# A change to a kernel

A Trainium2 kernel in raw Bass. Each change is traced through the code before it is run; then its result is given, and at the end why.

## The inputs

From the reference program:

~~~python
D_MODEL = 2048
BATCH = 1
SEQ = 512
DEPTH = 1
CTX_LEN = 256
GRID_W = 64
ROPE_BASE = 10000.0
EPS = 1e-6
NEG = -1e30
BLOCK = 128
MLA_HEADS = 8
MLA_NOPE = 128
MLA_ROPE = 64
MLA_V = 128
MLA_Q_RANK = 512
MLA_KV_RANK = 512
MLA_WIDTH = MLA_HEADS * MLA_V
SWA_HEADS = 16
SWA_KV_HEADS = 4
SWA_GROUP = SWA_HEADS // SWA_KV_HEADS
SWA_HEAD_DIM = 64
SWA_WIDTH = SWA_HEADS * SWA_HEAD_DIM
SWA_KV_WIDTH = SWA_KV_HEADS * SWA_HEAD_DIM
WINDOW = 128
IN_SPLITS = (MLA_Q_RANK, MLA_KV_RANK, MLA_ROPE, MLA_WIDTH,
             SWA_WIDTH, SWA_KV_WIDTH, SWA_KV_WIDTH, SWA_WIDTH,
             D_MODEL, D_MODEL)
IN_WIDTH = 512 + 512 + 64 + 1024 + 1024 + 256 + 256 + 1024 + 2 * D_MODEL
kernel_name = "hybrid_mla_swa_sink_gated_dit_block"
_drawn_inputs = setup_inputs
def setup_inputs(seed: int = 0) -> dict:
    key = jax.random.key(seed)
    ks = jax.random.split(key, 20)
    D = D_MODEL
    def nrm(k, shape, fan_in):
        return jax.random.normal(k, shape, jnp.float32) * (fan_in ** -0.5)
    return {
        "x": jax.random.normal(ks[0], (BATCH, SEQ, D), jnp.float32),
        "c": jax.random.normal(ks[1], (BATCH, D), jnp.float32),
        "ctx": jax.random.normal(ks[2], (BATCH, CTX_LEN, D), jnp.float32),
        "c_ctx": jax.random.normal(ks[3], (D,), jnp.float32),
        "w_ada": nrm(ks[4], (DEPTH, D, 3 * D), D),
        "b_ada": 0.02 * jax.random.normal(ks[5], (DEPTH, 3 * D), jnp.float32),
        "norm_g": 1.0 + 0.02 * jax.random.normal(ks[6], (DEPTH, D), jnp.float32),
        "w_in": nrm(ks[7], (DEPTH, D, IN_WIDTH), D),
        "b_in": 0.02 * jax.random.normal(ks[8], (DEPTH, IN_WIDTH), jnp.float32),
        "q_norm_g": 1.0 + 0.02 * jax.random.normal(ks[9], (DEPTH, MLA_Q_RANK), jnp.float32),
        "kv_norm_g": 1.0 + 0.02 * jax.random.normal(ks[10], (DEPTH, MLA_KV_RANK), jnp.float32),
        "w_uq": nrm(ks[11], (DEPTH, MLA_Q_RANK, MLA_HEADS * (MLA_NOPE + MLA_ROPE)), MLA_Q_RANK),
        "w_ukv": nrm(ks[12], (DEPTH, MLA_KV_RANK, MLA_HEADS * (MLA_NOPE + MLA_V)), MLA_KV_RANK),
        "sink": jax.random.normal(ks[13], (DEPTH, SWA_HEADS), jnp.float32),
        "w_branch_a": nrm(ks[14], (DEPTH, MLA_WIDTH, D), MLA_WIDTH),
        "w_branch_b": nrm(ks[15], (DEPTH, SWA_WIDTH, D), SWA_WIDTH),
        "w_out": nrm(ks[16], (DEPTH, D, D), D),
        "final_g": 1.0 + 0.02 * jax.random.normal(ks[17], (D,), jnp.float32),
    }
def setup_inputs(seed=0):
    import zlib
    import numpy as np
    out = dict(_drawn_inputs(seed))
    spreads = {}
    factors = {'b_ada': 5.177,
     'norm_g': 8.0,
     'b_in': 7.587,
     'q_norm_g': 8.0,
     'kv_norm_g': 8.0,
     'sink': 8.0,
     'final_g': 2.826}
    for name, (base, spread) in spreads.items():
        noise = np.random.default_rng([zlib.crc32(name.encode()), seed]).standard_normal(out[name].shape)
        drawn = base * np.exp(spread * noise) if base else spread * noise
        out[name] = __import__('jax').numpy.asarray(drawn.astype(out[name].dtype))
    for name, factor in factors.items():
        out[name] = (out[name] * factor).astype(out[name].dtype)
    return out
~~~

## The kernel

This version passes the check below. Parts that the changes do not touch are left out, as marked.

~~~python
import concourse.bass as bass
from concourse import mybir
from contextlib import ExitStack
F32 = mybir.dt.float32
F32R = mybir.dt.float32r
ALU = mybir.AluOpType
ACT = mybir.ActivationFunctionType
AX = mybir.AxisListType
P = 128
D = 2048
SEQ, CTX = 512, 256
TOK = SEQ + CTX
# ... lines 13 to 17 left out
MLA_HEADS, NOPE, ROPE = 8, 128, 64
MLA_SCALE = float(NOPE + ROPE) ** -0.5
SWA_HEADS, KV_GROUPS, HD = 16, 4, 64
GROUP = SWA_HEADS // KV_GROUPS
SWA_SCALE = float(HD) ** -0.5
QB = SEQ // P
# ... lines 24 to 33 left out
U_MLA = U_SWA + KV_GROUPS * 8 - 4
U_MG = U_MLA + MLA_HEADS * 4
U_OUT = U_MG + KT * 6
U_END = U_OUT + 32
B_SWA, B_MLA, B_MG = 13, 13 + 16, 13 + 16 + 8
B_END = B_MG + 32
# ... lines 40 to 57 left out
def build(nc, xT_d, x_d, cT_d, gate_w_d, pair_d, b_adaT_d, b_gate_d, norm_gT_d, stream_d, biasT_d, qn_gT_d, kvn_gT_d,
          sink_d, final_g_d, cos_d, sin_d, rot_d, ident_d, masks_d, out_d):
    es = ExitStack()
    with es:
        base = (nc.sbuf_base + 63) // 64 * 64
        KB = 1024
        def at(name, off_kb, shape, dt=F32):
            return nc.alloc_sbuf_tensor_at(name, shape, dt, offset=base + int(off_kb * KB))
# ... lines 66 to 74 left out
        cos = at("cos", 96, [P, SEQ])
        sin = at("sin", 98, [P, SEQ])
# ... lines 77 to 82 left out
        D0 = 105
        bias = small[:, 0:B_END]
# ... lines 85 to 118 left out
        kpe_lo = at("kpe_lo", D0 + 23, [P, TOK], F32R)
        ks_f = at("ks_f", D0 + 26, [P, 2, TOK])
        vT_f = at("vT_f", D0 + 32, [P, 2, TOK])
        kraw = at("kraw", D0 + 38, [P, 2, TOK])
        krot = at("krot", D0 + 44, [P, SEQ])
        nsq_kv = at("nsq_kv", D0 + 46, [P, RT, TOK])
        nsq_q = at("nsq_q", D0 + 58, [P, RT, SEQ])
        nrstd = at("nrstd", D0 + 46, [P, 2, TOK])
        q_st = at("q_st", D0 + 38, [P, GROUP, SEQ], F32R)
        k_hi2 = at("k_hi2", D0 + 46, [P, TOK], F32R)
        k_lo2 = at("k_lo2", D0 + 49, [P, TOK], F32R)
        v_st = at("v_st", D0 + 52, [P, QB + CB, P], F32R)
# ... lines 131 to 137 stand in the diff
        qf2 = at("qf2", D0 + 94.25, [P, 2, SEQ])
        gate_e = at("gate_e", D0 + 80.25, [P, SEQ])
        qt = at("qt", D0 + 98.25, [P, SEQ])
        o_low = at("o_low", D0 + 100.25, [64, SEQ])
        qn_hi = at("qn_hi", D0 + 0, [P, SEQ], F32R)
        qn_lo = at("qn_lo", D0 + 2, [P, SEQ], F32R)
        qr_st = at("qr_st", D0 + 4, [P, SEQ], F32R)
        kn_hi = at("kn_hi", D0 + 6, [P, TOK], F32R)
        kn_lo = at("kn_lo", D0 + 9, [P, TOK], F32R)
        v_hi = at("v_hi", D0 + 12, [P, QB + CB, P], F32R)
        v_lo = at("v_lo", D0 + 15, [P, QB + CB, P], F32R)
        qrf = at("qrf", D0 + 18, [64, SEQ])
# ... lines 150 to 155 left out
        prob = at("prob", D0 + 96, [P, 2, TOK])
        a_gate = at("a_gate", D0 + 90, [P, SEQ])
# ... lines 158 to 176 left out
        ps = es.enter_context(nc.psum_tensor("ps", [P, 8, 512], F32))
# ... lines 178 to 182 left out
        w_hi_done, w_lo_done, w_used = sems("w_hi_done w_lo_done w_used")
# ... lines 184 to 193 left out
        swa_q_out, swa_q_rotated, swa_q_step, swa_q_mixed, swa_q_hi, swa_q_lo = sems("swa_q_out swa_q_rotated swa_q_step swa_q_mixed swa_q_hi swa_q_lo")
# ... lines 195 to 197 left out
        swa_gate_z, swa_gate_exp, swa_gate_step, swa_gated, swa_gated_hi, swa_gated_lo, swa_spilled = sems(
            "swa_gate_z swa_gate_exp swa_gate_step swa_gated swa_gated_hi swa_gated_lo swa_spilled")
        mla_v_proj, mla_qr_proj = sem("mla_v_proj"), sem("mla_qr_proj")
        mla_qk_hi, mla_qk_lo, mla_qr_out, mla_q_rotated, mla_q_step, mla_q_mixed, mla_qr_hi, mla_qr_lo = sems(
            "mla_qk_hi mla_qk_lo mla_qr_out mla_q_rotated mla_q_step mla_q_mixed mla_qr_hi mla_qr_lo")
# ... lines 203 to 205 left out
        mla_gate_z, mla_gate_exp, mla_gate_step, mla_free, mla_gated_hi, mla_gated_lo, mla_spilled = sems(
            "mla_gate_z mla_gate_exp mla_gate_step mla_free mla_gated_hi mla_gated_lo mla_spilled")
# ... lines 208 to 223 left out
        def _(sp):
# ... lines 225 to 227 left out
            consts = [(pair, pair_d), (b_ada, b_adaT_d), (norm_g, norm_gT_d), (bias, biasT_d), (qn_g, qn_gT_d),
                      (kvn_g, kvn_gT_d), (sink, sink_d), (ident[:, :], ident_d), (rot[:, :], rot_d),
                      (masks_f[:, :, :], masks_d), (cos[:, :], cos_d), (sin[:, :], sin_d)]
            for dst, src in consts:
                sp.dma_start(dst, src).then_inc(const_in, 16)
            def load(u, s):
                sp.wait_ge(w_lo_done, u - (RAWS - 1))
                sp.dma_start(raw[:, s, :], (stream_d[u] if isinstance(u, int) else stream_d[bass.ds(u, 1)].rearrange("u p n -> (u p) n"))).then_inc(raw_full[s], 16)
# ... lines 236 to 250 left out
            for g in range(KV_GROUPS):
# ... lines 252 to 258 left out
            with sp.Fori(0, MLA_HEADS - 1) as h:
                head_loads(h, range(4))
                spill(spill_a[bass.ds(h, 1)], a_stage[:, :, :], mla_gated_hi, mla_gated_lo, h + 1, mla_spilled)
            head_loads(MLA_HEADS - 1, range(3))
            sp.wait_ge(swa_spilled, 9 * 16)
            sp.wait_ge(w_used, U_MG - 2)
# ... lines 265 to 270 left out
            def merge_loads(r):
                for j in range(4):
                    for i in range(6):
                        if i < 4:
                            n = r * 16 + (4 * j + i)
                            sp.wait_ge(g_lo_done, n + 1)
                            sp.dma_start(g_w[:, :], gate_w_d[n] if isinstance(n, int) else
                                         gate_w_d[bass.ds(n, 1)].rearrange("u p n -> (u p) n")).then_inc(gate_w_in, 16)
# ... lines 279 to 286 left out
                sp.dma_start(spill_gate[r] if isinstance(r, int) else spill_gate[bass.ds(r, 1)].rearrange("c v n -> (c v) n"),
# ... lines 288 to 291 left out
            sp.wait_ge(w_used, U_OUT - 1)
# ... lines 293 to 296 left out
            sp.wait_ge(w_used, U_OUT)
# ... lines 298 to 308 left out
        def _(g):
            def split_lo(u, s, w):
                g.wait_ge(w_hi_done, u + 1)
                g.tensor_tensor(w_lo[:, w, :], raw[:, s, :], w_hi[:, w, :].bitcast(F32), ALU.subtract).then_inc(w_lo_done, 1)
            g.wait_ge(x_rstd, 1)
            for i in range(4):
                for k in range(4 * i, 4 * i + 4):
                    g.tensor_tensor(xT[:, k, :], xT[:, k, :], rstd[:, :], ALU.mult).then_inc(x_normed, 1)
                g.wait_ge(scale_made, i + 1)
                for k in range(4 * i, 4 * i + 4):
                    g.wait_ge(x_normed, k + 1)
                    for v, c in ((0, slice(0, SEQ)), (1, slice(SEQ, TOK))):
                        ins = g.tensor_scalar(xT[:, k, c], xT[:, k, c], scale1[:, k, v:v + 1], shift[:, k, v:v + 1], ALU.mult, ALU.add)
                    ins.then_inc(h_made, 1)
            g.wait_ge(w_lo_done, U_Z)
# ... lines 324 to 329 left out
        def _(pe):
            mm = nc.tensor.matmul
            PASS = ((w_hi, 0), (w_hi, 1), (w_lo, 0))
            def ada_unit(u, a, bank):
                pe.wait_ge(w_lo_done, u + 1)
# ... lines 335 to 338 left out
                ins.then_inc(w_used, 1)
# ... lines 340 to 346 left out
            def proj(w, kts, lat, ctx, k0=0, parts=None):
                for k in kts:
                    kk = k - k0
                    for n, (wt, lo) in enumerate(PASS):
                        wk = (parts[wt is w_lo] if parts else wt[:, w, :])[:, kk * P:kk * P + P]
                        st, sp_ = k == 0 and n == 0, k == KT - 1 and n == 2
                        ins = mm(lat, wk, (h_lo if lo else h_hi)[:, k, :], start=st, stop=sp_)
                        if ctx is not None:
                            ins = mm(ctx, wk, (hc_lo if lo else hc_hi)[:, k, :], start=st, stop=sp_)
                return ins
            def proj_tile(u, par, lat, ctx):
                for half in range(2):
                    pe.wait_ge(w_lo_done, u + half + 1)
                    proj((par + half) % WS, range(half * 8, half * 8 + 8), lat, ctx, half * 8).then_inc(w_used, 1)
            pe.wait_ge(silu_ready, 1)
            for n in range(CHUNKS):
# ... lines 363 to 379 left out
                if i >= 0:
                    u = early_unit(i)
                    pe.wait_ge(w_lo_done, u + 1)
                    if i == EARLY - 1:
                        pe.wait_ge(ada_row_ready, CHUNKS - 1)
                    for k in range(8):
# ... lines 386 to 389 left out
                        ins = proj(0, [k], *z_out(i), 0, w_parts(u))
                    ins.then_inc(w_used, 1)
            for t in range(EARLY):
                pe.wait_ge(w_lo_done, U_S + t + 1)
                for k in range(8, KT):
                    if t == 0:
                        pe.wait_ge(h_ready, k + 1)
                    ins = proj(t % WS, [k], *z_out(t), 8)
                ins.then_inc(w_used, 1)
# ... lines 399 to 442 left out
            def swa_scores(g, s):
# ... lines 444 to 449 left out
                elif s == 0:
                    pe.wait_ge(swa_q_lo, g * 4 + 2)
# ... lines 452 to 454 left out
                if s == 3 * GROUP:
                    pe.wait_ge(swa_q_lo, g * 4 + 4)
# ... lines 457 to 467 left out
            def swa_filler(g, s):
                shares = 2 if g < KV_GROUPS - 1 else 4
                f, part = s // shares, s % shares
                u = U_SWA + 8 * g + f
                if part == 0:
                    pe.wait_ge(w_lo_done, u + 1)
                    if f in (2, 4) and g < KV_GROUPS - 1:
# ... lines 475 to 479 left out
                ks = range((f % 2) * 8 + part * (8 // shares), (f % 2) * 8 + (part + 1) * (8 // shares))
                ins = proj(u % WS, ks, ps[:, 7, :], None, (f % 2) * 8)
                if part == shares - 1:
                    ins.then_inc(w_used, 1)
# ... lines 484 to 502 left out
            for g in range(KV_GROUPS):
                last = g == KV_GROUPS - 1
                for s in range(16):
# ... lines 506 to 508 left out
                    if s in ROTATE and not last:
# ... lines 510 to 513 left out
                    if s % GROUP == 0 and g + s:
                        blk = g * QB + s // GROUP - 1
                        if blk % QB in (1, 2) and not last:
# ... lines 517 to 519 left out
                    if s == 15 and not last:
                        swa_scores(g + 1, 0)
            swa_values(KV_GROUPS - 1, QB - 1)
# ... lines 523 to 539 left out
            def mla_transpose(h, s):
                tb = two_banks(4)
                pe.wait_ge(mla_prob, h * QB + (s + 1))
                if s >= 1:
                    pe.wait_ge(mla_pT_lo, h * QB + s)
                for k in range(QB + CB):
                    ins = nc.tensor.transpose(tb[:, k * P:k * P + P], prob[:, s % 2, k * P:k * P + P], ident[:, :])
                ins.then_inc(mla_pT, 1)
            lat, cx = slice(0, SEQ), slice(SEQ, TOK)
            pe.wait_ge(n_lo, RT)
            pe.wait_ge(swa_gate_z, 8)
            with pe.Fori(0, MLA_HEADS) as h:
                u0 = U_MLA
                def kv_proj(c0, b):
                    return mla_proj(0, 0, [
                        (ps[:, b, :], c0, lambda k: ckv_hi[:, k, lat], lambda k: ckv_lo[:, k, lat]),
# ... lines 556 to 566 stand in the diff
                    for p, (vv, pt) in enumerate(((v_hi, pt_hi), (v_lo, pt_hi), (v_hi, pt_lo))):
                        if p != 1:
                            pe.wait_ge(mla_pT_lo if p else mla_pT_hi, h * QB + (2 * half + 2))
                        for k in range(QB + CB):
                            ins = mm(ps[:, 6, cols], vv[:, k, :], pt[:, k, cols], start=p == 0 and k == 0,
                                     stop=p == 2 and k == QB + CB - 1)
                    return ins
                pe.wait_ge(w_lo_done, h * 4 + (u0 + 1))
                kv_proj(P, 2).then_inc(mla_v_proj, 1)
                kv_proj(0, 0).then_inc(w_used, 1)
                pe.wait_ge(mla_v_out, h + 1)
                for k in range(QB + CB):
                    ins = nc.tensor.transpose(two_banks(4)[:, k * P:k * P + P], prob[:, 0, k * P:k * P + P], ident[:, :])
                ins.then_inc(mla_v_T, 1)
                pe.wait_ge(mla_free, h + 1)
                pe.wait_ge(swa_out_free, 17)
                pe.wait_ge(n_lo, 2 * RT)
                pe.wait_ge(w_lo_done, h * 4 + (u0 + 2))
                q_proj(P, 6).then_inc(mla_qr_proj, 1)
                pe.wait_ge(mla_v_lo, h + 1)
# ... lines 587 to 602 stand in the diff
                pe.wait_ge(gate_row_ready, r + 1)
                for j in range(4):
                    u0 = U_MG + 6 * j
                    b0 = 4 * (j % 2)
                    def gate_tile(i):
                        k = 4 * j + i
                        pe.wait_ge(g_lo_done, r * 16 + (k + 2))
                        mm(ps[0:2, 6, :], silu_r[:, k, 0:2], g_hi[:, :], start=k == 0, stop=False)
                        mm(ps[0:2, 6, :], silu_r[:, k, 0:2], g_lo[:, :], start=False, stop=k == KT - 1).then_inc(g_used, 1)
                    pe.wait_ge(mg_free, r * 4 + (j + 1))
                    for i in range(4):
                        pe.wait_ge(w_lo_done, r * 24 + (u0 + i + 1))
                        proj(i % 2, range(i % 2 * 8, i % 2 * 8 + 8), ps[:, b0 + i // 2, :], None, i % 2 * 8).then_inc(w_used, 1)
                        gate_tile(i)
                    pe.wait_ge(mg_free, r * 4 + (j + 2))
                    for i, x in enumerate((B, A)):
                        pe.wait_ge((b_in, a_in)[i], (32, 8 * 16)[i])
                        pe.wait_ge(w_lo_done, r * 24 + (u0 + 4 + i + 1))
# ... lines 621 to 624 left out
                        ins.then_inc(w_used, 1)
# ... lines 626 to 629 left out
            with pe.Fori(0, 2) as r:
                for par in range(2):
                    if par:
                        pe.wait_ge(gate_ready, 4)
                    for c in range(8):
                        pe.wait_ge(w_lo_done, U_OUT + par * 8 + c + 1 + r * 16)
# ... lines 636 to 648 left out
                        ins.then_inc(w_used, 1)
        @block.scalar
        def _(act):
            def split_hi(c, off=0, per=0):
                if per == 0:
                    act.wait_ge(raw_full[c % RAWS], (c // RAWS + 1) * 16)
                    if w_slot(c)[1] > 0:
                        act.wait_ge(w_used, w_slot(c)[1])
                    act.copy(w_parts(c)[0], raw[:, c % RAWS, :]).then_inc(w_hi_done, 1)
                else:
                    act.wait_ge(raw_full[c % RAWS], (off * (per // RAWS) + (c // RAWS + 1)) * 16)
                    act.wait_ge(w_used, off * per + (c - 1))
                    act.copy(w_hi[:, c % WS, :], raw[:, c % RAWS, :]).then_inc(w_hi_done, 1)
            def biased(dst, src, b):
                return act.activation(dst, src, ACT.Identity, bias=b)
            act.wait_ge(c_in, 16)
            act.activation(silu_e, cT, ACT.Exp, scale=-1.0).then_inc(silu_exp, 1)
            split_hi(0)
# ... lines 667 to 669 left out
            def row_out(n):
                act.wait_ge(w_used, chunk_unit(n) + 8)
# ... lines 672 to 679 left out
            for u in range(1, U_S + 1):
                split_hi(u)
# ... lines 682 to 689 left out
                if u == U_ROOT:
                    act.wait_ge(sq_added, KT)
                    act.wait_ge(const_made, 1)
                    act.activation(rstd[:, 0:SEQ], ps[:, 6, :], ACT.Sqrt, scale=1.0 / D, bias=eps_c)
                    act.activation(rstd[:, SEQ:TOK], ps[:, 7, 0:CTX], ACT.Sqrt, scale=1.0 / D, bias=eps_c).then_inc(x_root, 1)
# ... lines 695 to 701 left out
            split_hi(U_S + 1)
            h_hi_of(14)
            h_hi_of(15)
            def z_tile_out(t, used):
                lat, ctx = z_out(t)
                i = t // 2
                act.wait_ge(w_used, used)
                if t % 2:
                    biased(cq[:, i, :], lat, bias[:, t:t + 1]).then_inc(z_bank_free, 1)
                else:
                    biased(ckv[:, i, 0:SEQ], lat, bias[:, t:t + 1]).then_inc(z_bank_free, 1)
                    biased(ckv[:, i, SEQ:TOK], ctx, bias[:, t:t + 1]).then_inc(z_bank_free, 1)
            act.wait_ge(h_ready, KT)
            for t in range(EARLY):
                split_hi(U_S + t + 2)
                z_tile_out(t, U_S + t + 1)
            for t in range(EARLY, 8):
                u = U_Z + 2 * (t - EARLY)
                split_hi(u + 2)
                z_tile_out(t, u + 2)
                split_hi(u + 3)
            def rank_roots():
                act.wait_ge(n_sum, 1)
                for row, cols, src in ((0, slice(0, SEQ), ps[:, 5, :]), (0, slice(SEQ, TOK), ps[:, 6, 0:CTX]), (1, slice(0, SEQ), ps[:, 7, :])):
                    act.activation(nrstd[:, row, cols], src, ACT.Sqrt, scale=1.0 / RANK, bias=eps_c).then_inc(n_root, 1)
            for t in range(5):
                u = U_REST + 2 * t
                split_hi(u + 2)
                act.wait_ge(w_used, u + 2)
# ... lines 731 to 734 left out
                biased(kraw[:, t % 2, 0:SEQ], ps[:, t % 2, :], bias[:, 8 + t:9 + t])
                biased(kraw[:, t % 2, SEQ:TOK], ps[:, 2 + t % 2, 0:CTX], bias[:, 8 + t:9 + t]).then_inc(z_rest_out, 1)
                split_hi(u + 3)
# ... lines 738 to 746 left out
            split_hi(U_Q + 2)
            act.wait_ge(w_used, U_Q + 2)
            biased(qf2[:, 0, :], ps[:, 7, :], bias[:, B_SWA:B_SWA + 1]).then_inc(swa_q_out, 1)
            act.wait_ge(v_T_ready, 2)
            act.copy(vT_f[:, 1, :], two_banks(5)[:, 0:TOK]).then_inc(v_T_out, 1)
            split_hi(U_Q + 3)
            split_hi(U_Q + 4)
            act.wait_ge(w_used, U_Q + 4)
            biased(qf2[:, 1, :], ps[:, 4, :], bias[:, B_SWA + 1:B_SWA + 2]).then_inc(swa_q_out, 1)
            split_hi(U_Q + 5)
            act.wait_ge(n_scaled, 2 * RT)
            def swa_softmax(g, s):
# ... lines 759 to 762 left out
                    act.wait_ge(swa_pT, n - 1)
                act.activation(sprob[:, s % 2, 0:wn], two_banks(2 * (s % 2))[:, 769 - wn:769], ACT.Exp,
                               bias=neg_max[:, s % 2:s % 2 + 1], scale=SWA_SCALE,
                               accum_out=row_sum[:, s % 2:s % 2 + 1]).then_inc(swa_exp, 1)
            def swa_keys(g, part):
                kr = ks_f[64 * (g % 2):64 * (g % 2) + 64, g // 2, K_PARTS[part]]
                act.copy(k_hi2[0:64, K_PARTS[part]], kr)
                act.copy(k_hi2[64:P, K_PARTS[part]], kr).then_inc(swa_k_hi, 1)
            def swa_queries(g, part, j):
                n, c = 4 * g + 2 * part + j, Q_PARTS[part]
                act.wait_ge(swa_q_mixed, 2 * g + j + 1)
                act.copy(q_st[0:64, 2 * j, c], qf2[0:64, j, c])
# ... lines 775 to 782 stand in the diff
                act.copy(o_low[:, :], ps[64:P, 6, :]).then_inc(swa_out_low, 1)
            def swa_values_hi(g):
# ... lines 785 to 798 stand in the diff
                act.wait_ge(swa_spilled, (2 * g + j + 1) * 16)
                act.copy(s_stage[:, 0, :], b_T[:, j, :]).then_inc(swa_gated_hi, 1)
            for part in (0, 1):
                swa_keys(0, part)
            for j in range(2):
                swa_queries(0, 0, j)
            swa_softmax(0, 0)
            swa_keys(0, 2)
            for j in range(2):
                swa_queries(0, 1, j)
            swa_values_hi(0)
            for g in range(KV_GROUPS):
                last = g == KV_GROUPS - 1
                shares = 4 if last else 2
                for s in range(16):
# ... lines 814 to 817 left out
                    elif not last:
                        swa_keys(g + 1, 1)
                    if s % shares == shares - 1:
                        split_hi(U_SWA + 8 * g + s // shares + 2)
                        if s in (3, 7) and not last:
                            j = s // 4
                            act.wait_ge(w_used, U_SWA + 8 * g + 2 * j + 2)
                            if j == 0:
                                act.wait_ge(swa_q_lo, 4 * g + 4)
                            c = B_SWA + 4 * (g + 1) + j
                            biased(qf2[:, j, :], ps[:, 7, :], bias[:, c:c + 1]).then_inc(swa_q_out, 1)
# ... lines 829 to 834 left out
                    if s == 15 and not last:
# ... lines 836 to 839 left out
                    if s in (13, 14) and not last:
# ... lines 841 to 847 left out
                    if last and 4 <= s < 4 + RT:
                        act.wait_ge(swa_v_lo, KV_GROUPS)
                        act.wait_ge(swa_k_lo, 3 * KV_GROUPS)
                        act.copy(ckv_hi[:, s - 4, :], ckv[:, s - 4, :]).then_inc(n_hi, 1)
                    if s == (7 if last else 11):
# ... lines 853 to 855 left out
            swa_out_low_of(KV_GROUPS * QB - 1)
            for k in range(RT):
                act.copy(cq_hi[:, k, :], cq[:, k, :]).then_inc(n_hi, 1)
            swa_gated_hi_of(3, 0)
            swa_gated_hi_of(3, 1)
            act.wait_ge(n_lo, 2 * RT)
            def mla_softmax(h, s):
                act.wait_ge(mla_negmax, h * QB + (s + 1))
                if s >= 2:
                    act.wait_ge(mla_pT, h * QB + (s - 1))
                act.activation(prob[:, s % 2, :], two_banks(2 * (s % 2))[:, 0:TOK], ACT.Exp,
                               bias=neg_max[:, s % 2:s % 2 + 1], scale=MLA_SCALE,
                               accum_out=row_sum[:, s % 2:s % 2 + 1]).then_inc(mla_exp, 1)
# ... lines 869 to 886 stand in the diff
                        mla_softmax(h, s + 1)
                    if s % 2 == 0:
# ... lines 889 to 897 stand in the diff
            act.wait_ge(mla_spilled, 9 * 16)
            act.wait_ge(nbias_made, 1)
            with act.Fori(0, 4) as r:
                for j in range(4):
                    u0 = U_MG + 6 * j
                    def gate_hi(i):
                        k = 4 * j + i
                        act.wait_ge(gate_w_in, (r * 16 + (k + 1)) * 16)
                        act.wait_ge(g_used, r * 16 + k) if k else act.wait_ge(gate_row_ready, r + 1)
                        act.copy(g_hi[:, :], g_w[:, :]).then_inc(g_hi_done, 1)
                    gate_hi(0)
                    split_hi(u0 + 2, r, 24)
                    gate_hi(1)
                    for i, sg in enumerate((sg_a, sg_b)):
                        act.wait_ge(w_used, r * 24 + (u0 + 2 * i + 2))
                        if i == 0:
                            act.wait_ge(mg_free, r * 4 + (j + 2))
                        else:
                            split_hi(u0 + 5, r, 24)
                        act.activation(sg[:, :], ps[:, 4 * (j % 2) + i, :], ACT.Exp, scale=-1.0,
                                       bias=nbias[:, bass.ds(r * 8 + (B_MG + 2 * j + i), 1)]).then_inc(mg_exp, 1)
                        if i == 0:
                            split_hi(u0 + 3, r, 24)
                            gate_hi(2)
                            split_hi(u0 + 4, r, 24)
# ... lines 923 to 927 left out
                    split_hi(u0 + 6, r, 24)
                    split_hi(u0 + 7, r, 24)
            act.wait_ge(w_used, U_OUT)
# ... lines 931 to 933 left out
            def out_chunk(r, par, last):
                for c in range(8):
                    if not (last and c >= 6):
                        split_hi(U_OUT + par * 8 + c + 2, r, 16)
                for t in range(QB):
# ... lines 939 to 943 left out
                    act.activation(y_sq[:, :], y[:, t, (2 * r + par) * 512:(2 * r + par) * 512 + 512], ACT.Square,
                                   accum_out=sumsq[:, (slice(col, col + 1) if isinstance(col, int) else bass.ds(col, 1))]).then_inc(o_squared, 1)
# ... lines 946 to 950 left out
            act.activation(tok_ms, tok_ms, ACT.Sqrt, scale=1.0 / D, bias=eps_c).then_inc(o_root, 1)
        @block.vector
        def _(dve):
            tt, ts, stt = dve.tensor_tensor, dve.tensor_scalar, dve.scalar_tensor_tensor
# ... lines 955 to 960 left out
            dve.memset(row_inv, 0.0).then_inc(mla_free, 1)
# ... lines 962 to 968 left out
            ts(silu_e, silu_e, 1.0, None, ALU.add).then_inc(silu_step, 1)
            dve.wait_ge(silu_step, 1)
            dve.reciprocal(silu_e, silu_e).then_inc(silu_step, 1)
            dve.wait_ge(silu_step, 2)
            tt(silu_c, silu_e, cT, ALU.mult).then_inc(silu_step, 1)
# ... lines 974 to 977 left out
            def split_lo(u):
                dve.wait_ge(w_hi_done, u + 1)
                tt(w_parts(u)[1], raw[:, u % RAWS, :], f(w_parts(u)[0]), ALU.subtract).then_inc(w_lo_done, 1)
            def column_out(n):
                part, cols = n % 2, slice(4 * (n // 2), 4 * (n // 2) + 4)
                dve.wait_ge(ada_col_ready, n + 1)
                tt((shift, scale1)[part][:, cols, :], ps[:, 2, 0:8].rearrange("p (f v) -> p f v", v=2),
                   b_ada[:, KT * part + cols.start:KT * part + cols.stop, :], ALU.add).then_inc(ada_col_out, 1)
                if part:
                    dve.wait_ge(ada_col_out, n + 1)
                    stt(scale1[:, cols, :], scale1[:, cols, :], 1.0, norm_g[:, cols, :], ALU.add, ALU.mult).then_inc(scale_made, 1)
# ... lines 989 to 993 left out
            for u in range(U_S):
                split_lo(u)
                if u == chunk_unit(1) + 2:
                    dve.wait_ge(const_in, 12 * 16)
                    ts(nbias, bias, -1.0, None, ALU.mult)
                    ts(sink8, sink, 1.0 / SWA_SCALE, None, ALU.mult).then_inc(nbias_made, 1)
                if u in column_after:
                    column_out(column_after[u])
                if u == U_ROOT:
                    dve.wait_ge(x_root, 1)
                    dve.reciprocal(rstd[:, :], rstd[:, :]).then_inc(x_rstd, 1)
# ... lines 1005 to 1013 left out
            for k in range(RT):
                tt(nsq_kv[:, k, :], ckv[:, k, :], ckv[:, k, :], ALU.mult).then_inc(n_sq, 1)
                tt(nsq_q[:, k, :], cq[:, k, :], cq[:, k, :], ALU.mult).then_inc(n_sq, 1)
            for t in range(3):
# ... lines 1018 to 1020 left out
                tt(krot[0:m, :], ps[0:m, 4, :], sin[0:m, :], ALU.mult).then_inc(k_step, 1)
                if t >= 1:
                    dve.tensor_copy(ks_f[:, t - 1, SEQ:TOK], kraw[:, t % 2, SEQ:TOK])
                tt(dst, kraw[0:m, t % 2, 0:SEQ], cos[0:m, :], ALU.mult).then_inc(k_step, 1)
                dve.wait_ge(k_step, 2 * t + 2)
                tt(dst, dst, krot[0:m, :], ALU.add).then_inc(k_roped, 1)
# ... lines 1027 to 1032 left out
            dve.reciprocal(nrstd[:, 0, :], nrstd[:, 0, :]).then_inc(n_rstd, 1)
            dve.reciprocal(nrstd[:, 1, 0:SEQ], nrstd[:, 1, 0:SEQ]).then_inc(n_rstd, 1)
            dve.wait_ge(n_rstd, 2)
            for k in range(RT):
                stt(ckv[:, k, :], ckv[:, k, :], kvn_g[:, k:k + 1], nrstd[:, 0, :], ALU.mult, ALU.mult).then_inc(n_scaled, 1)
                stt(cq[:, k, :], cq[:, k, :], qn_g[:, k:k + 1], nrstd[:, 1, 0:SEQ], ALU.mult, ALU.mult).then_inc(n_scaled, 1)
            def row_max(n, s, src, scores, max_done, negmax_done, scale):
# ... lines 1040 to 1042 left out
                ts(neg_max[:, s:s + 1], neg_raw[:, s:s + 1], scale, None, ALU.mult).then_inc(negmax_done, 1)
            def normalise(n, s, p, exp_done, inv_done, prob_done):
                dve.wait_ge(exp_done, n)
                dve.reciprocal(row_inv[:, s:s + 1], row_sum[:, s:s + 1]).then_inc(inv_done, 1)
                dve.wait_ge(inv_done, n)
                ts(p, p, row_inv[:, s:s + 1], None, ALU.mult).then_inc(prob_done, 1)
# ... lines 1049 to 1053 left out
            def sigmoid_of(e, n, step):
                ts(e, e, 1.0, None, ALU.add).then_inc(step, 1)
                dve.wait_ge(step, n + 1)
                dve.reciprocal(e, e).then_inc(step, 1)
                dve.wait_ge(step, n + 2)
            def swa_rope(n):
# ... lines 1060 to 1063 left out
                tt(qt[:, :], ps[:, (5 + j if n < 2 else 6), :], sin[:, :], ALU.mult)
                tt(qf2[:, j, :], qf2[:, j, :], cos[:, :], ALU.mult).then_inc(swa_q_step, 1)
                dve.wait_ge(swa_q_step, n + 1)
                tt(qf2[:, j, :], qf2[:, j, :], qt[:, :], ALU.add).then_inc(swa_q_mixed, 1)
            def swa_keys_lo(g, part):
                rows, c = slice(64 * (g % 2), 64 * (g % 2) + 64), K_PARTS[part]
                dve.wait_ge(swa_k_hi, 3 * g + part + 1)
                tt(k_lo2[0:64, c], ks_f[rows, g // 2, c], f(k_hi2[rows, c]), ALU.subtract)
                tt(k_lo2[64:P, c], ks_f[rows, g // 2, c], f(k_hi2[rows, c]), ALU.subtract).then_inc(swa_k_lo, 1)
            def swa_queries_lo(g, part, j):
                c = Q_PARTS[part]
                dve.wait_ge(swa_q_hi, 4 * g + 2 * part + j + 1)
                dve.wait_ge(swa_q_mixed, 2 * g + j + 1)
                tt(q_st[64:P, 2 * j, c], qf2[0:64, j, c], f(q_st[0:64, 2 * j, c]), ALU.subtract)
                tt(q_st[64:P, 2 * j + 1, c], qf2[64:P, j, c], f(q_hiT[64:P, c]), ALU.subtract).then_inc(swa_q_lo, 1)
            def swa_block_out(blk):
                g, b = blk // QB, blk % QB
                dve.wait_ge(swa_out_low, blk + 1)
                if g and b == 0:
                    dve.wait_ge(swa_gated_lo, 2 * g)
                for odd in range(2):
                    ins = tt(b_T[64 * odd:64 * odd + 64, :, b * P:b * P + P],
                             ps[0:64, 6, :].rearrange("p (j o n) -> p j o n", o=2, n=P)[:, :, odd, :],
                             o_low[:, :].rearrange("p (j o n) -> p j o n", o=2, n=P)[:, :, odd, :], ALU.add)
                ins.then_inc(swa_out_free, 1)
# ... lines 1089 to 1099 stand in the diff
                dve.wait_ge(swa_out_free, g * 4 + 5)
                tt(b_T[:, j, :], b_T[:, j, :], s_gate[:, j, :], ALU.mult).then_inc(swa_gated, 1)
            def swa_gated_lo_of(g, j):
                dve.wait_ge(swa_gated_hi, 2 * g + j + 1)
                tt(s_stage[:, 1, :], b_T[:, j, :], f(s_stage[:, 0, :]), ALU.subtract).then_inc(swa_gated_lo, 1)
            swa_rope(0)
            swa_rope(1)
            for part in (0, 1):
                swa_keys_lo(0, part)
            for j in range(2):
                swa_queries_lo(0, 0, j)
            swa_unit(0, 0)
# ... lines 1112 to 1115 left out
            for g in range(KV_GROUPS):
                last = g == KV_GROUPS - 1
                for s in range(16):
# ... lines 1119 to 1122 left out
                    elif not last:
                        swa_keys_lo(g + 1, 1)
                    if s in ((7, 15) if last else (11, 15)):
                        j = int(s == 15)
                        c = B_SWA + 4 * g + 2 + j
                        u = U_SWA + 8 * g + (0 if last else 4) + 2 * j + 2
                        dve.wait_ge(w_used, u)
                        ts(s_gate[:, j, :], ps[:, 7, :], bias[:, c:c + 1], None, ALU.add).then_inc(swa_gate_z, 1)
                    if n == 0 and g * 4 + b >= 1:
                        swa_block_out(g * 4 + b - 1)
                        if s == 0:
                            swa_values_lo(g)
                    dve.wait_ge(swa_pT_hi, g * 16 + s + 1)
                    tt(spt_lo[:, 0:nb, n, :], two_banks(4)[:, 0:nb * P].rearrange("p (k n) -> p k n", n=P),
                       f(spt_hi[:, 0:nb, n, :]), ALU.subtract).then_inc(swa_pT_lo, 1)
                    if s == 15 and not last:
                        swa_unit(g + 1, 0)
                        swa_keys_lo(g + 1, 2)
                        for j in range(2):
                            swa_queries_lo(g + 1, 1, j)
# ... lines 1143 to 1157 stand in the diff
                        swa_queries_lo(g + 1, 0, s - 13)
            for k in range(RT):
                dve.wait_ge(n_hi, k + 1)
                tt(ckv_lo[:, k, :], ckv[:, k, :], f(ckv_hi[:, k, :]), ALU.subtract).then_inc(n_lo, 1)
            swa_block_out(KV_GROUPS * QB - 1)
            for k in range(RT):
                dve.wait_ge(n_hi, RT + k + 1)
                tt(cq_lo[:, k, :], cq[:, k, :], f(cq_hi[:, k, :]), ALU.subtract).then_inc(n_lo, 1)
            swa_gate_of(3, 1)
            for j in range(2):
                swa_gated_of(3, j)
            for j in range(2):
                swa_gated_lo_of(3, j)
            dve.wait_ge(swa_spilled, 9 * 16)
            def mla_unit(h, s):
                n = h * QB + (s + 1)
                row_max(n, s % 2, two_banks(2 * (s % 2))[:, 0:TOK], mla_s, mla_max, mla_negmax, MLA_SCALE)
# ... lines 1175 to 1204 stand in the diff
                dve.wait_ge(mla_gate_step, h * 3 + 3)
                dve.wait_ge(mla_out, h + 1)
                tt(a_gate[:, :], ps[:, 6, :], a_gate[:, :], ALU.mult).then_inc(mla_free, 1)
                dve.wait_ge(mla_gated_hi, h + 1)
                tt(a_stage[:, 1, :], a_gate[:, :], f(a_stage[:, 0, :]), ALU.subtract).then_inc(mla_gated_lo, 1)
                dve.wait_ge(mla_gated_lo, h + 1)
            with dve.Fori(0, 4) as r:
                for j in range(4):
                    def gate_lo(i):
                        k = 4 * j + i
                        dve.wait_ge(g_hi_done, r * 16 + (k + 1))
                        tt(g_lo[:, :], g_w[:, :], f(g_hi[:, :]), ALU.subtract).then_inc(g_lo_done, 1)
                    gate_lo(0)
                    gate_lo(1)
                    for i, sg in enumerate((sg_a, sg_b)):
# ... lines 1220 to 1223 left out
                        sigmoid_of(sg[:, :], (r * 8 + (2 * j + i)) * 2, mg_step)
                    for i, sg in ((1, sg_b), (0, sg_a)):
                        dve.wait_ge(mg_step, r * 16 + (4 * j + 2 * i + 2))
                        dve.wait_ge(w_used, r * 24 + (U_MG + 6 * j + 6 - i))
                        tt(sg[:, :], sg[:, :], ps[:, 2 + i, :], ALU.mult).then_inc(mg_mixed, 1)
                    dve.wait_ge(mg_mixed, r * 8 + (2 * j + 2))
                    tt(m_f[:, bass.ds(r * 4 + j, 1), :].rearrange("p a n -> p (a n)"), sg_a[:, :], sg_b[:, :], ALU.add).then_inc(mg_free, 1)
# ... lines 1231 to 1236 left out
            for c in range(4):
                dve.wait_ge(gate_bc_sum, c + 1)
                gc = gate_bc[:, c * 512:c * 512 + 512]
                tt(gc, gc, ps[:, 4 + c, :], ALU.add).then_inc(gate_ready, 1)
# ... lines 1241 to 1244 left out
            with dve.Fori(0, 2) as r:
                for par in range(2):
                    cc = bass.ds(r * 1024 + par * 512, 512)
                    dve.wait_ge(w_used, r * 16 + (U_OUT + par * 8 + 8))
                    for t in range(QB):
                        n = (r * 2 + par) * QB + (t + 1)
                        tt(y_add[:, t, :], ps[:, 4 * par + t, :], gate_bc[:, cc], ALU.mult).then_inc(o_free, 1)
                        dve.wait_ge(o_free, n + 2 * QB)
                        tt(y[:, t, cc], y[:, t, cc], y_add[:, t, :], ALU.add).then_inc(o_added, 1)
            dve.wait_ge(o_squared, 4 * QB)
            dve.tensor_reduce(tok_ms, sumsq.rearrange("p (n t) -> p t n", t=QB), AX.X, ALU.add).then_inc(o_ms, 1)
            dve.wait_ge(o_root, 1)
            dve.reciprocal(tok_inv, tok_ms).then_inc(o_inv, 1)
            dve.wait_ge(o_inv, 1)
            for t in range(QB):
                stt(y[:, t, :], y[:, t, :], tok_inv[:, t:t + 1], fin_g[:, :], ALU.mult, ALU.mult).then_inc(o_final, 1)
def rope_tables(np):
# ... lines 1262 to 1277 left out
    return np.cos(ang).astype(np.float32), np.sin(ang).astype(np.float32), rot, np.eye(P, dtype=np.float32), masks
def kernel(**inputs):
# ... lines 1280 to 1292 left out
    for g in range(KV_GROUPS):
        swa_cols += [q_s + 256 * g, q_s + 256 * g + P, gate_b + 256 * g, gate_b + 256 * g + P]
        if g < KV_GROUPS - 1:
# ... lines 1296 to 1318 left out
    for h in range(MLA_HEADS):
        q0, k0 = h * (NOPE + ROPE), h * 256
        units.append(rank_unit(w_ukv, [(k0, k0 + 256)]))
# ... lines 1322 to 1338 left out
    cos, sin, rot, ident, masks = rope_tables(np)
    b_ada = a["b_ada"][0]
    data = {
# ... lines 1342 to 1355 left out
        "cos": cos, "sin": sin, "rot": rot, "ident": ident, "masks": masks,
# ... lines 1357 to 1367 left out
~~~

## The check

Each version is built for the chip and then run in the instruction-level simulator with its race detector on. The run must end, and the outputs must be finite and agree with the reference within bounds. A version can fail by a data race, a semaphore race, a deadlock, NaN or inf, wrong values, a read of memory that it has not written, or a refusal by the build. The simulator fills memory that was never written with NaN and refuses most reads of bytes that still belong to an earlier tile. The race detector takes semaphore waits and drains, with what follows from them, as order. Queue order serves between TensorE's matmuls and transposes, except in the row-tile case below; on another engine it does not order a compute instruction's write after an earlier compute instruction's read, whatever the distance. It also counts as data races, when nothing orders them, two engines on one PSUM bank and 32-partition quadrant, reads included; two matmuls from different row tiles of one tiling mode into one bank and quadrant; and two Pool instructions in which different Q7 cores both read or both write the same 16 partitions, the cores being counted from each operand's start partition. A wait on an engine's compute instruction covers its earlier compute instructions. Most reads of SBUF or PSUM bytes last written under another tensor's name are refused, padding included.

## Change 1, to the kernel above

~~~diff
--- before.py
+++ after.py
@@ -131,7 +131,7 @@
         spt_hi = at("spt_hi", D0 + 55, [P, 5, GROUP, P], F32R)
         spt_lo = at("spt_lo", D0 + 65, [P, 5, GROUP, P], F32R)
         sprob = at("sprob", D0 + 75, [P, 2, 5 * P + 1])
-        q_hiT = at("q_hiT", D0 + 80.25, [P, SEQ], F32R)
+        q_hiT = at("q_hiT", D0 + 100.25, [P, SEQ], F32R)
         s_gate = at("s_gate", D0 + 82.25, [P, 2, SEQ])
         b_T = at("b_T", D0 + 86.25, [P, 2, SEQ])
         s_stage = at("s_stage", D0 + 90.25, [P, 2, SEQ], F32R)
@@ -556,11 +556,11 @@
                         (ps[:, b + 1, 0:CTX], c0, lambda k: ckv_hi[:, k, cx], lambda k: ckv_lo[:, k, cx])])
                 def q_proj(c0, b):
                     return mla_proj(0, 1, [(ps[:, b, :], c0, lambda k: cq_hi[:, k, :], lambda k: cq_lo[:, k, :])])
-                def filler(part):
-                    if part % 2 == 0:
-                        pe.wait_ge(w_lo_done, h * 4 + (u0 + 3 + part // 2))
-                    ins = proj(part // 2, range(4 * part, 4 * part + 4), ps[:, 7, :], None, (part // 2) * 8)
-                    if part % 2 == 1:
+                def filler(k0, k1):
+                    if k0 % 8 == 0:
+                        pe.wait_ge(w_lo_done, h * 4 + (u0 + 3 + k0 // 8))
+                    ins = proj(k0 // 8, range(k0, k1), ps[:, 7, :], None, k0 // 8 * 8)
+                    if k1 % 8 == 0:
                         ins.then_inc(w_used, 1)
                 def values(half):
                     cols = slice(half * 256, half * 256 + 256)
@@ -587,16 +587,17 @@
                 q_proj(0, 4).then_inc(w_used, 1)
                 pe.wait_ge(mla_qr_out, h + 1)
                 mm(ps[:, 5, :], rot[0:64, :], qrf[:, :], start=True, stop=True).then_inc(mla_q_rotated, 1)
-                filler(0)
+                filler(0, 4)
                 pe.wait_ge(mla_qk_lo, h * 2 + 2)
                 pe.wait_ge(mla_qr_lo, h + 1)
                 mla_scores(h, 0)
                 for s in range(QB - 1):
                     mla_scores(h, s + 1)
-                    filler(s + 1)
+                    filler(*((4, 8), (8, 12), (12, 14))[s])
                     mla_transpose(h, s)
                 values(0)
                 mla_transpose(h, QB - 1)
+                filler(14, 16)
                 values(1).then_inc(mla_out, 1)
             pe.wait_ge(mla_free, MLA_HEADS + 1)
             with pe.Fori(0, 4) as r:
@@ -775,8 +776,6 @@
                 act.copy(q_st[0:64, 2 * j + 1, c], qf2[64:P, j, c])
                 if n:
                     act.wait_ge(swa_q_lo, n)
-                if g:
-                    act.wait_ge(swa_gate_step, 6 * g - 3)
                 act.copy(q_hiT[64:P, c], qf2[64:P, j, c]).then_inc(swa_q_hi, 1)
             def swa_out_low_of(blk):
                 act.wait_ge(swa_out, blk + 1)
@@ -785,14 +784,8 @@
                 act.copy(v_st[:, :, 0:64], vT_of(g)).then_inc(swa_v_hi, 1)
             def swa_gate_exp_of(g, j):
                 act.wait_ge(swa_gate_z, 2 * g + j + 1)
-                if j == 0:
-                    act.wait_ge(swa_q_lo, 4 * g + 4)
-                    if g:
-                        act.wait_ge(swa_gate_step, 6 * g)
-                else:
-                    act.wait_ge(swa_gate_step, 6 * g + 3)
-                    if g < KV_GROUPS - 1:
-                        act.wait_ge(swa_q_lo, 4 * g + 8)
+                if g + j:
+                    act.wait_ge(swa_gate_step, 3 * (2 * g + j))
                 act.activation(gate_e[:, :], s_gate[:, j, :], ACT.Exp, scale=-1.0).then_inc(swa_gate_exp, 1)
             def swa_gated_hi_of(g, j):
                 act.wait_ge(swa_gated, 2 * g + j + 1)
@@ -869,18 +862,19 @@
             with act.Fori(0, MLA_HEADS) as h:
                 u0 = U_MLA
                 act.wait_ge(mla_v_proj, h + 1)
-                act.wait_ge(mla_free, h + 1)
                 act.copy(prob[:, 0, :], two_banks(2)[:, 0:TOK]).then_inc(mla_v_out, 1)
-                split_hi(u0 + 2, h, 4)
+                act.wait_ge(w_used, h * 4 + (u0 + 1))
                 act.copy(kn_hi[:, :], two_banks(0)[:, 0:TOK]).then_inc(mla_qk_hi, 1)
                 act.wait_ge(mla_v_T, h + 1)
                 act.copy(v_hi[:, :, :], two_banks(4)[:, 0:TOK].rearrange("p (k n) -> p k n", n=P)).then_inc(mla_v_hi, 1)
+                split_hi(u0 + 2, h, 4)
                 act.wait_ge(mla_qr_proj, h + 1)
                 act.copy(qrf[:, :], ps[0:64, 6, :]).then_inc(mla_qr_out, 1)
-                split_hi(u0 + 3, h, 4)
+                act.wait_ge(w_used, h * 4 + (u0 + 2))
                 act.copy(qn_hi[:, :], ps[:, 4, :]).then_inc(mla_qk_hi, 1)
                 act.wait_ge(mla_q_mixed, h + 1)
                 act.copy(qr_st[0:64, :], qrf[:, :]).then_inc(mla_qr_hi, 1)
+                split_hi(u0 + 3, h, 4)
                 mla_softmax(h, 0)
                 for s in range(QB):
                     if s < QB - 1:
@@ -889,9 +883,8 @@
                         split_hi(u0 + 4 + s // 2, h, 4)
                     act.wait_ge(mla_pT, h * QB + (s + 1))
                     act.copy(pt_hi[:, :, s * P:s * P + P], two_banks(4)[:, 0:TOK].rearrange("p (k n) -> p k n", n=P)).then_inc(mla_pT_hi, 1)
-                    if s == QB - 2:
-                        act.wait_ge(mla_gate_z, h + 1)
-                        act.activation(prob[:, 0, 0:SEQ], a_gate[:, :], ACT.Exp, scale=-1.0).then_inc(mla_gate_exp, 1)
+                act.wait_ge(mla_gate_z, h + 1)
+                act.activation(prob[:, 1, 0:SEQ], a_gate[:, :], ACT.Exp, scale=-1.0).then_inc(mla_gate_exp, 1)
                 act.wait_ge(mla_free, h + 2)
                 act.wait_ge(mla_spilled, (h + 1) * 16)
                 act.copy(a_stage[:, 0, :], a_gate[:, :]).then_inc(mla_gated_hi, 1)
@@ -1089,11 +1082,18 @@
             def swa_values_lo(g):
                 dve.wait_ge(swa_v_hi, g + 1)
                 tt(v_st[:, :, 64:P], vT_of(g), f(v_st[:, :, 0:64]), ALU.subtract).then_inc(swa_v_lo, 1)
-            def swa_gate_of(g, j):
-                n = 2 * g + j
-                dve.wait_ge(swa_gate_exp, n + 1)
-                sigmoid_of(gate_e[:, :], n * 3, swa_gate_step)
-                tt(s_gate[:, j, :], s_gate[:, j, :], gate_e[:, :], ALU.mult).then_inc(swa_gate_step, 1)
+            def swa_gate_of(g, j, pieces=range(4)):
+                n = 3 * (2 * g + j)
+                for p in pieces:
+                    if p == 0:
+                        dve.wait_ge(swa_gate_exp, 2 * g + j + 1)
+                        ts(gate_e[:, :], gate_e[:, :], 1.0, None, ALU.add).then_inc(swa_gate_step, 1)
+                        dve.wait_ge(swa_gate_step, n + 1)
+                    ins = dve.reciprocal(gate_e[:, p * P:p * P + P], gate_e[:, p * P:p * P + P])
+                    if p == 3:
+                        ins.then_inc(swa_gate_step, 1)
+                        dve.wait_ge(swa_gate_step, n + 2)
+                        tt(s_gate[:, j, :], s_gate[:, j, :], gate_e[:, :], ALU.mult).then_inc(swa_gate_step, 1)
             def swa_gated_of(g, j):
                 n = 2 * g + j
                 dve.wait_ge(swa_gate_step, n * 3 + 3)
@@ -1143,15 +1143,19 @@
                     if s in ROTATE and not last:
                         swa_rope(2 * g + 2 + ROTATE.index(s))
                     if g and s == 0:
-                        swa_gate_of(g - 1, 1)
+                        swa_gate_of(g - 1, 1, (1, 2))
                         swa_gated_of(g - 1, 0)
                     if g and s == 1:
+                        swa_gate_of(g - 1, 1, (3,))
                         swa_gated_of(g - 1, 1)
                         swa_gated_lo_of(g - 1, 0)
                     if g and s == 2:
                         swa_gated_lo_of(g - 1, 1)
-                    if s == (8 if last else 12):
-                        swa_gate_of(g, 0)
+                    p = s - (8 if last else 12)
+                    if 0 <= p < 4:
+                        swa_gate_of(g, 0, (p,))
+                    if s == 15 and not last:
+                        swa_gate_of(g, 1, (0,))
                     if s in (13, 14) and not last:
                         if s == 13:
                             swa_keys_lo(g + 1, 0)
@@ -1175,30 +1179,31 @@
                 normalise(n, s % 2, prob[:, s % 2, :], mla_exp, mla_inv, mla_prob)
             with dve.Fori(0, MLA_HEADS) as h:
                 u0 = U_MLA
+                rope_cos, rope_sin = prob[0:64, 1, 0:SEQ], a_gate[0:64, :]
                 dve.wait_ge(mla_qk_hi, h * 2 + 1)
                 tt(kn_lo[:, :], two_banks(0)[:, 0:TOK], f(kn_hi[:, :]), ALU.subtract).then_inc(mla_qk_lo, 1)
                 dve.wait_ge(mla_v_hi, h + 1)
                 tt(v_lo[:, :, :], two_banks(4)[:, 0:TOK].rearrange("p (k n) -> p k n", n=P), f(v_hi[:, :, :]), ALU.subtract).then_inc(mla_v_lo, 1)
+                dve.wait_ge(mla_qr_out, h + 1)
+                tt(rope_cos, qrf[:, :], cos[0:64, :], ALU.mult)
+                dve.wait_ge(mla_q_rotated, h + 1)
+                tt(rope_sin, ps[0:64, 5, :], sin[0:64, :], ALU.mult).then_inc(mla_q_step, 1)
+                dve.wait_ge(mla_q_step, h + 1)
+                tt(qrf[:, :], rope_cos, rope_sin, ALU.add).then_inc(mla_q_mixed, 1)
                 dve.wait_ge(mla_qk_hi, h * 2 + 2)
                 tt(qn_lo[:, :], ps[:, 4, :], f(qn_hi[:, :]), ALU.subtract).then_inc(mla_qk_lo, 1)
-                dve.wait_ge(mla_q_rotated, h + 1)
-                tt(a_gate[0:64, :], ps[0:64, 5, :], sin[0:64, :], ALU.mult)
-                tt(qrf[:, :], qrf[:, :], cos[0:64, :], ALU.mult).then_inc(mla_q_step, 1)
-                dve.wait_ge(mla_q_step, h + 1)
-                tt(qrf[:, :], qrf[:, :], a_gate[0:64, :], ALU.add).then_inc(mla_q_mixed, 1)
                 dve.wait_ge(mla_qr_hi, h + 1)
                 tt(qr_st[64:P, :], qrf[:, :], f(qr_st[0:64, :]), ALU.subtract).then_inc(mla_qr_lo, 1)
                 mla_unit(h, 0)
                 for s in range(QB):
                     if s < QB - 1:
                         mla_unit(h, s + 1)
-                    if s == QB - 2:
-                        dve.wait_ge(w_used, h * 4 + (u0 + 4))
-                        ts(a_gate[:, :], ps[:, 7, :], bias[:, bass.ds(h + B_MLA, 1)], None, ALU.add).then_inc(mla_gate_z, 1)
                     dve.wait_ge(mla_pT_hi, h * QB + (s + 1))
                     tt(pt_lo[:, :, s * P:s * P + P], two_banks(4)[:, 0:TOK].rearrange("p (k n) -> p k n", n=P),
                        f(pt_hi[:, :, s * P:s * P + P]), ALU.subtract).then_inc(mla_pT_lo, 1)
-                e = prob[:, 0, 0:SEQ]
+                dve.wait_ge(w_used, h * 4 + (u0 + 4))
+                ts(a_gate[:, :], ps[:, 7, :], bias[:, bass.ds(h + B_MLA, 1)], None, ALU.add).then_inc(mla_gate_z, 1)
+                e = prob[:, 1, 0:SEQ]
                 dve.wait_ge(mla_gate_exp, h + 1)
                 sigmoid_of(e, h * 3, mla_gate_step)
                 tt(a_gate[:, :], a_gate[:, :], e, ALU.mult).then_inc(mla_gate_step, 1)
~~~

### Trace

1. Hunks in order.
 - `q_hiT` moves from D0+80.25 to D0+100.25, the bytes of `o_low` and the tail of `prob`.
 - `filler(part)` becomes `filler(k0, k1)`: bank 7, `w_lo_done`, `w_used`.
 - PE head loop: the shares are now (0,4), (4,8), (8,12), (12,14), and (14,16) after the last `mla_transpose`.
 - ACT `swa_queries`: a `swa_gate_step` wait is removed.
 - ACT `swa_gate_exp_of`: the `swa_q_lo` waits are removed and the step waits are merged.
 - ACT head loop: the `mla_free` wait is removed, two `split_hi` calls move later, explicit `w_used` waits are added, and the gate Exp moves after the loop into `prob[:, 1]`.
 - DVE `swa_gate_of`: cut into four reciprocal pieces, spread over steps.
 - DVE head loop: rope moves ahead of `qn_lo` and uses `prob[0:64, 1]` and `a_gate`; gate z and sigmoid move after the loop.

2. Does `q_hiT` collide with `o_low` at D0+100.25? `o_low` is `[64, SEQ]`, so it has partitions 0 to 63. `q_hiT` is written by `act.copy(q_hiT[64:P, c], ...)` and read by DVE as `f(q_hiT[64:P, c])`, partitions 64 to 127. The printed uses have no byte in common. Part of PE's `swa_scores` is left out. `gate_e` now has 80.25 to 82.25 alone, so the removed `swa_q_lo` and `swa_gate_step` waits guarded only the old sharing. `q_hiT` reuse by ACT is still held by `act.wait_ge(swa_q_lo, n)`.

3. `swa_gate_of` counts. With n = 3(2g+j), piece 0 adds one step and waits for n+1; piece 3 adds the second, waits for n+2, and the product adds the third. For g=0, j=0 that is 1, 2, 3 over s=12 to 15. For j=1, piece 0 at s=15 gives 4, pieces 1 and 2 run at the next group's s=0, and piece 3 at s=1 gives 5 and 6. `swa_gated_of(g-1, 1)` follows piece 3 and waits for 6. ACT's Exp for j=1 waits for `3 * (2 * g + j)` = 3, which piece 3 of j=0 gives just before in the same s=15 pass. For the last group, pieces 0 to 3 run at s=8 to 11 and j=1 runs whole afterwards. The ACT lines that call `swa_gate_exp_of` are left out, so their exact place stays open. The counts themselves agree.

4. `prob` and `a_gate` reuse at the head's start. In head 0, DVE writes `prob[0:64, 1, 0:SEQ]` (99 to 101) over the old `qt` and `o_low`. `swa_gated_of(3, j)` waits `swa_out_free` for 17, which covers the last `o_low` read. In later heads the previous reader of `prob[:, 1]` is the sigmoid product, and `dve.wait_ge(mla_gate_step, h * 3 + 3)` follows it. `a_gate` was last read under `mla_gated_hi` and `mla_gated_lo`, both waited for by DVE. ACT's softmax for s=1 overwrites `prob[:, 1]` only after `mla_negmax`, which comes after the rope sum on DVE.

5. The removed `mla_free` wait in ACT: at the end of head h ACT waits `mla_free` for h+2, which is the value the removed line asked of head h+1. In head 0 the value 1 came only from the `row_inv` memset. `prob[:, 0]` itself was last read by the s=2 transpose, covered by the `mla_pT` waits.

6. Rope order. ACT copies `qrf`; PE's rotation increments `mla_q_rotated`; DVE forms both products, waits `mla_q_step`, and overwrites `qrf`, whose PE read is covered by `mla_q_rotated`. ACT issues `qn_hi` before waiting on `mla_q_mixed`, and DVE waits on `qn_hi` only after it has increased `mla_q_mixed`. No cycle arises here. Bank 4 is read by ACT and then by DVE through `mla_qk_hi`; bank 5 is read after `mla_q_rotated`.

7. `filler` arithmetic. Share (0,4) waits `w_lo_done` for h*4+u0+3; (4,8) ends with `w_used` = h*4+u0+3; (8,12) waits for h*4+u0+4; (12,14) neither waits nor increments; (14,16) has k1 % 8 = 0 and brings `w_used` to h*4+u0+4. Slots and the stop at k=15 are right. The fourth `w_used` increment of the head is therefore now issued after `mla_transpose(h, QB - 1)`.

8. Who waits for that fourth increment? DVE's gate z does, after its loop. ACT does as well: in its s loop `if s % 2 == 0:` runs `split_hi(u0 + 4 + s // 2, h, 4)`. At s=0, c = u0+4 and `act.wait_ge(w_used, off * per + (c - 1))` asks for h*4+u0+3, given by share (4,8), which PE issues before the s=0 transpose. At s=2, c = u0+5 and the wait asks for h*4+u0+4, given only by share (14,16).

9. Can PE reach share (14,16) while ACT stands at that wait in s=2?
 - ACT has issued `mla_softmax(h, 3)` and the `pt_hi` copies for s=0 and 1, so `mla_pT_hi` is h*4+2. The copy for s=2 comes after `split_hi`.
 - PE passes `mla_scores(h, 3)`, share (12,14), `mla_transpose(h, 2)` (which needs `mla_pT_lo` h*4+2, available) and `values(0)` (h*4+2 on both halves, available).
 - PE then enters `mla_transpose(h, 3)`: `if s >= 1: pe.wait_ge(mla_pT_lo, h * QB + s)` asks for h*4+3.
 - DVE gives that value only after `dve.wait_ge(mla_pT_hi, h * QB + (s + 1))` with s=2, that is h*4+3.
 - ACT gives `mla_pT_hi` h*4+3 only after the blocked `split_hi(u0 + 5)`.

 So ACT waits on PE, PE on DVE, and DVE on ACT. Before the change the last share came ahead of `mla_transpose(h, 2)`, so ACT was released.

10. Could `w_used` be one ahead and break the cycle? The head's increments are the v/k projection (u0+1), the q projection (u0+2) and the two fillers (u0+3, u0+4). ACT's new wait before `kn_hi` asks for h*4+u0+1, and DVE's wait before reading finished bank 7 asks for h*4+u0+4. The numbering has no slack, and no other printed PE line in the head increments `w_used`. The Trainium skill describes the engines as having their own instruction streams and meeting only through semaphores, and ScalarE's queue as strict FIFO, so ACT cannot issue the `pt_hi` copy ahead of its wait.

11. Weighing: the space move, the split gate and the rope reorder close on printed lines, apart from left-out call sites in the sliding-window part. The cycle in step 9 needs no particular timing and already arises in head 0. The forecast is that the kernel stops there, with ACT on `w_used`, PE on `mla_pT_lo` and DVE on `mla_pT_hi`.

Verdict before the run: it deadlocks (chance of passing: 3 in 100).

### Result

The version deadlocked.

~~~text
DeadlockException: Deadlock detected!
simulate(): machine quiescent with 47 timeline(s) still parked — deadlock:
  core 0 I-351: parked on SemWait { wait: SyncWait { sync_type: semaphore, id: 209, ant_name: Some("mla_gated_hi"), wait_mode: sem_ge_reg, wait_value: None, wait_reg: Some("SP_tmp_348") }, receive_overhead_ns: 0 }
  core 0 I-4756: parked on SemWait { wait: SyncWait { sync_type: semaphore, id: 203, ant_name: Some("mla_probT_lo"), wait_mode: sem_ge_reg, wait_value: None, wait_reg: Some("PE_tmp_4722") }, receive_overhead_ns: 29 }
~~~

## Trying a fix

Step 9 found this. The message's PE line, parked on `mla_probT_lo`, fits its `mla_pT_lo` wait; SP's `mla_gated_hi` wait is downstream. A repair must let ACT issue the s=2 `pt_hi` copy before `split_hi(u0 + 5)`, leaving share (14,16) late.

~~~diff
--- before.py
+++ after.py
@@ -880,8 +880,10 @@
                     if s < QB - 1:
                         mla_softmax(h, s + 1)
-                    if s % 2 == 0:
-                        split_hi(u0 + 4 + s // 2, h, 4)
+                    if s == 0:
+                        split_hi(u0 + 4, h, 4)
                     act.wait_ge(mla_pT, h * QB + (s + 1))
                     act.copy(pt_hi[:, :, s * P:s * P + P], two_banks(4)[:, 0:TOK].rearrange("p (k n) -> p k n", n=P)).then_inc(mla_pT_hi, 1)
+                    if s == QB - 2:
+                        split_hi(u0 + 5, h, 4)
                 act.wait_ge(mla_gate_z, h + 1)
                 act.activation(prob[:, 1, 0:SEQ], a_gate[:, :], ACT.Exp, scale=-1.0).then_inc(mla_gate_exp, 1)
~~~

The s=2 copy lets DVE raise `mla_pT_lo` to h*4+3; PE can then issue the last transpose and share (14,16), which releases `split_hi(u0 + 5)` before ACT's s=3 copy. Unit order and every count stay the same, and the slot is still guarded by `w_used`. The remaining risk is a race hidden by the stop, in the reuse of `prob`, or at left-out sites around the moved `q_hiT`. The printed waits appear to cover both. Chance of passing: 85 in 100.

The patched version passed the check.

The pass confirms that the ring of step 9 was the fault and that issuing the s=2 `pt_hi` copy before `split_hi(u0 + 5, h, 4)` cures it; the patched version was not run on a chip. Share (14,16) stays late and the rest of the change stays in place. ACT's s=3 copy now stands behind that `split_hi`, and so behind share (14,16). By the printed waits the split could also stand after the loop. No hunk was tested alone.

## Why change 1 failed

A wait may not stand on an engine ahead of work that the awaited increment itself depends on. The rule follows from the code's waits, with the Trainium skill's statement that ScalarE's queue is strict FIFO. In the passing kernel, `filler(s + 1)` finished the share ahead of `mla_transpose(h, 2)`, so the wait at s=2 was met in time. A chip would hang on the same waits (not run).

The trace in hindsight. The forecast was right. Steps 8 and 9 decided it, and both hold. Step 1 is wrong on one point: on DVE only the gate z moves after the loop. The sigmoid already stood there, and only its buffer changes, from `prob[:, 0, 0:SEQ]` to `prob[:, 1, 0:SEQ]`.

Step 11 places the stop in head 0; the message names no head, but the waits give it. Steps 2 and 3 left doubts on unprinted lines, the left-out part of `swa_scores` and the `swa_gate_exp_of` calls. The patched version keeps both edits, so the check accepts them.

To carry over. When a change moves the last increment of a semaphore later on one engine, list every wait that needs that value on the other engines and check whether the work now placed before the increment depends on what those engines do after the wait.
